# A change to a kernel

A Trainium2 kernel in Tile. Each change is traced through the code before it is run; then its result is given, and at the end why.

## The inputs

From the reference program:

~~~python
D_MODEL = 1024
BATCH = 1
SEQ = 256
DEPTH = 2
HEAD_DIM = 64
ROPE_THETA = 10000.0
A_HEADS = 8
A_CONFIGS = ((128, 1), (512, 4), (2048, 16))
B_HEADS = 8
B_KV_HEADS = 2
B_WINDOW = 128
C_HEADS = 8
IDX_HEADS = 8
IDX_DIM = 64
TOPK_MAX = 256
QUERY_BLOCK = 128
BAND_BLOCK = 128
D_FF = 2816
LN_EPS = 1e-5
DN_ALPHA = (2 * DEPTH) ** 0.25
DN_BETA = (8 * DEPTH) ** -0.25
A_W = A_HEADS * HEAD_DIM
B_QW = B_HEADS * HEAD_DIM
B_KW = B_KV_HEADS * HEAD_DIM
C_W = C_HEADS * HEAD_DIM
IN_SIZES = (A_W, A_W, A_W,
            B_QW, B_KW, B_KW,
            C_W, HEAD_DIM, HEAD_DIM,
            IDX_HEADS * IDX_DIM, IDX_DIM, IDX_HEADS,
            D_MODEL, D_MODEL, D_MODEL)
D_IN = sum(IN_SIZES)
D_ATTN = D_MODEL // 2
ATTN_HEADS = D_ATTN // HEAD_DIM
Q_BLOCK = 128
D_CONV = D_MODEL // 4
CONV_K = 3
D_POOL = D_MODEL // 4
POOL_WINDOWS = (2, 4, 8, 16)
POOL_GROUPS = len(POOL_WINDOWS)
POOL_GROUP_DIM = D_POOL // POOL_GROUPS
POOL_OUT_DIM = D_MODEL // POOL_GROUPS
def setup_inputs(seed=0):
    out = dict(first_inputs(seed))
    for name, value in second_inputs(seed + 1).items():
        if name != "x":
            out[name + "_2"] = value
    return out
def setup_inputs(seed=0):
    import zlib
    import numpy as np
    out = dict(_drawn_inputs(seed))
    spreads = {}
    factors = {'sink_b': 8.0, 'q_norm_g_2': 8.0, 'k_norm_g_2': 8.0, 'norm_ffn_g_2': 2.988}
    for name, (base, spread) in spreads.items():
        noise = np.random.default_rng([zlib.crc32(name.encode()), seed]).standard_normal(out[name].shape)
        drawn = base * np.exp(spread * noise) if base else spread * noise
        out[name] = __import__('jax').numpy.asarray(drawn.astype(out[name].dtype))
    for name, factor in factors.items():
        out[name] = (out[name] * factor).astype(out[name].dtype)
    return out
~~~

## The kernel

This version passes the check below. Parts that the changes do not touch are left out, as marked.

~~~python
# ... lines 1 to 3 stand in the diff
import concourse.bass as bass
import concourse.tile as tile
from concourse import mybir
from concourse._compat import with_exitstack
F32 = mybir.dt.float32
F32R = mybir.dt.float32r
I32 = mybir.dt.int32
AF = mybir.ActivationFunctionType
OP = mybir.AluOpType
AX = mybir.AxisListType
PSUM = bass.MemoryType.PSUM
S, D, DEPTH, DFF = 256, 1024, 2, 2816
NU = DFF // 256
HD = 64
ALPHA = (2 * DEPTH) ** 0.25
BIG = 1e30
_SZ = (512, 512, 512, 512, 128, 128, 512, 64, 64, 512, 64, 8, 1024, 1024, 1024)
_OFF = np.concatenate([[0], np.cumsum(_SZ)])
(QA, KA, VA, QB, KB, VB, QC, KC, VC, QI, KI, WI, GA, GB, GC) = _OFF[:15]
GQA_ORDER = [0, 4, 1, 5, 2, 6, 3, 7]
# ... lines 24 to 31 stand in the diff
    j = np.arange(128)[None, :]
    c[:, C_ID:C_ID + 128] = i == j
    pos = j - i
    def mult(dist):
        return ((dist >= 0) & (dist <= 128)).astype(np.float32) + \
# ... lines 37 to 47 stand in the diff
    c[:, C_PC + 128:C_PC + 256] = np.where(i - j >= 0, 0, BIG)
    c[:, C_U:C_U + 128] = i <= j
    c[:, C_U + 128:C_U + 256] = 1
    c[:, C_INV:C_INV + 32] = (10000.0 ** (-np.arange(0, 64, 2) / 64)).astype(np.float32)
# ... lines 52 to 59 left out
def slab_cols(w):
    n = w.shape[1] // 512
    return w.reshape(4, 2, 128, n, 512).transpose(3, 0, 2, 1, 4).reshape(n, 4, 128, 1024)
def slab_halves(w):
    m = w.shape[0] // 256
# ... lines 65 to 73 stand in the diff
    x = a["x"].reshape(S, D)
    o["x"] = x.reshape(2, 128, D)
    o["xt"] = x.T.reshape(8, 128, 2, 128).transpose(2, 1, 0, 3)
    o["pos"] = a["positions"].astype(np.int32).reshape(2, 128).T
    for l in range(DEPTH):
# ... lines 79 to 82 left out
        qb = w[:, QB:QB + 512].reshape(D, 8, HD)[:, GQA_ORDER].reshape(D, 512)
# ... lines 84 to 86 left out
        sm = np.concatenate([w[:, KC:KC + 64], w[:, KI:KI + 64], w[:, KB:KB + 128],
# ... lines 88 to 119 left out
def block_kernel(ctx: ExitStack, tc: tile.TileContext, I, out, stages=ALL):
    nc = tc.nc
    V, A, T, G = nc.vector, nc.scalar, nc.tensor, nc.gpsimd
    cpool = ctx.enter_context(tc.tile_pool(name="consts", bufs=1))
    wpool = ctx.enter_context(tc.tile_pool(name="weights", bufs=1))
    pages = ctx.enter_context(tc.tile_pool(name="pages", bufs=1))
    tmp = ctx.enter_context(tc.tile_pool(name="tmp", bufs=1))
# ... lines 127 to 130 left out
    def page(tag, shape, dt=F32, name="pg"):
        return pages.tile(shape, dt, tag=tag, bufs=BUFS[tag], name=name)
    def bank(tag):
        return psum.tile([128, 512], F32, tag=tag, bufs=BANKS[tag], name=tag)
    def small(n, dt=F32, name="sm", bufs=4):
        return tmp.tile([128, n], dt, tag=f"{name}{n}", bufs=bufs, name=name)
    def bcast(row, n, parts=128):
# ... lines 138 to 140 left out
    def split(dst_h, dst_l, src):
        A.activation(dst_h, src, AF.Copy)
        V.tensor_sub(dst_l, src, dst_h.bitcast(F32))
    def slab(src, n=1024):
        raw = wpool.tile([128, 1024], F32, tag="raw", bufs=NRAW, name="raw")
        nc.sync.dma_start(raw[:, :n], src)
        wh = wpool.tile([128, 1024], F32R, tag="wh", bufs=NSLOT, name="wh")
# ... lines 148 to 163 stand in the diff
    cw = cpool.tile([128, DEPTH * 6], F32, name="cw")
    qkg = cpool.tile([128, DEPTH * 2], F32, name="qkg")
    sink = cpool.tile([128, DEPTH * 8], F32, name="sink")
# ... lines 167 to 179 stand in the diff
        xt = page("qk", [128, 4, 128], name="xt")
        nc.sync.dma_start(xt, I["xt"][t][:, 4 * h:4 * h + 4])
        sl = (slice(None), slice(4 * h, 4 * h + 4), slice(t * 128, t * 128 + 128))
        split(XH[sl], XL[sl], xt)
# ... lines 184 to 200 left out
    def rope_tables():
# ... lines 202 to 206 left out
        parts, rest = [], two_pi
        for _ in range(3):
# ... lines 209 to 213 left out
        for t in range(2):
            rt = tmp.tile([128, 4, 64], F32, tag="sm", bufs=4, name="rt")
            a, kq, b, sc = rt[:, 0, :32], rt[:, 0, 32:], rt[:, 1], rt[:, 2]
# ... lines 217 to 227 left out
            A.activation(sc, b, AF.Sin)
            for v, f in ((0, 1.0), (1, -0.125)):
                V.tensor_scalar(RT[:, v, t, 0, :32], sc[:, :32], f, None, op0=OP.mult)
                V.tensor_scalar(RT[:, v, t, 0, 32:], sc[:, :32], f, None, op0=OP.mult)
                V.tensor_scalar(RT[:, v, t, 1, :32], sc[:, 32:], -f, None, op0=OP.mult)
# ... lines 233 to 239 stand in the diff
    HALVES = (slice(0, 512), slice(512, 1024))
    def mean_var(st):
        mv = small(2, name="mv")
        V.bn_aggr(mv, st.rearrange("p (a b) -> p a b", a=2))
        return mv
    def add_stats(t, O, c):
# ... lines 246 to 258 left out
    def rms_norm(t, mv, g):
        if mv is None:
            st = small(12, name="st")
            for i, hs in enumerate(HALVES):
                V.bn_stats(st[:, i * 6:i * 6 + 6], X[t][:, hs])
            mv = mean_var(st)
        h = page("o", [128, D], name="h")
        ve = small(1, name="ve")
        V.scalar_tensor_tensor(ve, mv[:, 0:1], mv[:, 0:1], mv[:, 1:2], op0=OP.mult, op1=OP.add)
        r = rsqrt(ve, 1, 1e-6)
# ... lines 269 to 281 stand in the diff
        rows = []
        for s in srcs:
            r = page(tag, [128, D], name="lnrow")
            nc.sync.dma_start(r, bcast(s, D))
            rows.append(r)
        return rows
# ... lines 288 to 311 stand in the diff
                f = order[2 * j + i]
                for k in range(8):
# ... lines 314 to 322 stand in the diff
            h = tmp.tile([128, 2, 256], F32, tag="ropb", bufs=2, name="h")
            def evac(j, p):
                th = tmp.tile([128, 256], F32, tag="pt", bufs=2, name="th")
                A.activation(th, p[:, :256], AF.Tanh, scale=0.5)
# ... lines 327 to 332 stand in the diff
                if kk == 0:
                    O[t, n] = bank(("s", "pt")[t])
                s = slice(t * 128, t * 128 + 128)
                mm3(O[t, n], (H[u][:, 0, k, s], H[u][:, 1, k, s]),
# ... lines 337 to 343 left out
        else:
# ... lines 345 to 347 left out
            w += [slab(w_in[0][s]) for s in range(1, 4)]
            load_xt(1, 0)
            load_xt(1, 1)
# ... lines 351 to 373 stand in the diff
                            out_mm(v, t, w, n)
        W = {u: out_slabs(u) for u in range(NU - TAIL, NU)}
        for t in range(2):
            for n in range(2):
                for u in range(NU - TAIL, NU):
                    out_mm(u, t, W[u], n)
# ... lines 380 to 516 stand in the diff
            a = a[:, :nh * 64].rearrange("p (h d) -> p h d", h=nh)
            b = b[:, :nh * 64].rearrange("p (h d) -> p h d", h=nh)
            tab = RT[:, v, t]
            V.tensor_tensor(a, p, tab[:, 0:1, :].to_broadcast([128, nh, 64]), op=OP.mult)
            V.tensor_tensor(b[:, :, :32], p[:, :, 32:],
                            tab[:, 1:2, :32].to_broadcast([128, nh, 32]), op=OP.mult)
            V.tensor_tensor(b[:, :, 32:], p[:, :, :32],
                            tab[:, 1:2, 32:].to_broadcast([128, nh, 32]), op=OP.mult)
            return a, b
        def rope_t(src, v, name):
            tr = page("qk", [128, 4, S], name=name)
# ... lines 528 to 534 stand in the diff
                b = (h % 2) * 64
                T.matmul(p, q[b:b + 64, h // 2, t * 128:t * 128 + 128],
                         k[b:b + 64, kslot(h), 0:128 * (t + 1)], start=True, stop=True)
            return f
        def kpen(c):
            return lambda t: K[:, c + 128:c + 256] if t == 0 else K[:, c:c + 256]
        ks = tmp.tile([128, 3, S], F32, tag="ks", bufs=1, name="ks")
        wi = small(16, name="wi", bufs=2)
        def evac_small(t, p):
            a, b = rope(p[:, :256].rearrange("p (h d) -> p h d", h=4), t, 0, 4)
            r = tmp.tile([128, 6, 64], F32, tag="sm", bufs=4, name="rsm")
            V.tensor_tensor(r[:, :4].rearrange("p (h c) d -> p h c d", c=2),
# ... lines 547 to 604 stand in the diff
            def evac(t, p):
                qs = tmp.tile([128, 8, 64], F32, tag="ropb", bufs=2, name="qs")
                A.activation(qs, p.rearrange("p (h d) -> p h d", h=8), AF.Copy)
                sq = tmp.tile([128, 8, 64], F32, tag="ropa", bufs=2, name="sq")
                A.activation(sq, qs, AF.Square)
                ss = small(8, name="ss")
                V.tensor_reduce(ss, sq, axis=AX.X, op=OP.add)
# ... lines 612 to 618 stand in the diff
        nc.sync.dma_start(wf, I[f"w2_f_{l}"])
        wfh = tmp.tile([128, 64], F32R, tag="wfh", bufs=1, name="wfh")
        wfl = tmp.tile([128, 64], F32R, tag="wfl", bufs=1, name="wfl")
# ... lines 622 to 624 left out
        for hb in range(2):
            nc.sync.dma_start(pws[hb * 64:hb * 64 + 64, 1], bcast(I[f"pool_s_{l}"][hb], 512, 64))
        V.tensor_tensor(pws[:, 0], pws[:, 0], pws[:, 1], op=OP.mult)
        pwp = page("op", [128, 2, 512], F32R, name="pwp")
        split(pwp[:, 0], pwp[:, 1], pws[:, 0])
# ... lines 630 to 661 stand in the diff
            n = 128 * (t + 1)
            T.matmul(p, qt[b:b + 64, h // 2, t * 128:t * 128 + 128],
# ... lines 664 to 669 stand in the diff
        project_t(w[3], lambda j, p: A.activation((z3, cb)[j], pairs(p), AF.Copy))
        def evac_c(j, p):
# ... lines 672 to 683 left out
        V.tensor_tensor(cv, cv, cb, op=OP.mult)
        cvp = page("op", [128, 2, 2, S], F32R, name="cvp")
# ... lines 686 to 700 left out
        for b in range(2):
            V.scalar_tensor_tensor(s2[:, b, 16:], s2[:, b, 16:], K[:, C_WIN + b:C_WIN + b + 1],
                                   u[:, b, 16:], op0=OP.mult, op1=OP.subtract)
# ... lines 704 to 717 stand in the diff
                r = slice(hb * 64, hb * 64 + 64)
                c = slice(n * 256, n * 256 + 256)
                for t in range(2):
                    ts = slice(t * 128, t * 128 + 128)
# ... lines 722 to 731 stand in the diff
        load_consts()
        setup()
    kind0, l0 = stages[0]
    if kind0 not in ("f1", "f2"):
        load_k()
        started()
# ... lines 738 to 744 stand in the diff
                load_xt(t, h)
    for i, (kind, l) in enumerate(stages):
        last = i + 1 == len(stages)
        row = None if last else rms_row(*stages[i + 1])
        first = kind in ("f1", "m1", "f2")
        srcs = []
        if first:
# ... lines 752 to 762 stand in the diff
            else:
                for h, hs in enumerate(HALVES):
                    V.scalar_tensor_tensor(X[t][:, hs], O[h], c, X[t][:, hs],
# ... lines 766 to 769 left out
            if first:
                layer_norm(t, mv, 1e-5 / ALPHA ** 2, rows[0], rows[1])
                mv = None
            if last:
# ... lines 774 to 791 stand in the diff
    nc = _bacc.Bacc("TRN2", target_bir_lowering=False, num_devices=1)
    arrays, aps = {}, {}
    for name, a in layout(inputs).items():
        arrays[f"in_{name}_dram"] = a
        aps[name] = nc.dram_tensor(f"in_{name}_dram", a.shape, mybir.dt.from_np(a.dtype),
                                   kind="ExternalInput").ap()
# ... lines 798 to 802 left out
~~~

## The check

Each version is built for the chip and then run in the instruction-level simulator with its race detector on. The run must end, and the outputs must be finite and agree with the reference within bounds. A version can fail by a data race, a semaphore race, a deadlock, NaN or inf, wrong values, a read of memory that it has not written, or a refusal by the build. The simulator fills memory that was never written with NaN and refuses most reads of bytes that still belong to an earlier tile. Tile gives a tile its slot at its first write; tiles of one tag take their slots in the order in which the code first writes them, while other ready work may be reordered; a deadlock over slots is found when the kernel is built. The race detector takes semaphore waits and drains, with what follows from them, as order. Queue order serves between TensorE's matmuls and transposes, except in the row-tile case below; on another engine it does not order a compute instruction's write after an earlier compute instruction's read, whatever the distance. It also counts as data races, when nothing orders them, two engines on one PSUM bank and 32-partition quadrant, reads included; two matmuls from different row tiles of one tiling mode into one bank and quadrant; and two Pool instructions in which different Q7 cores both read or both write the same 16 partitions, the cores being counted from each operand's start partition. A wait on an engine's compute instruction covers its earlier compute instructions. Most reads of SBUF or PSUM bytes last written under another tensor's name are refused, padding included.

## Change 1, to the kernel above

~~~diff
--- before.py
+++ after.py
@@ -1,3 +1,4 @@
+import heapq
 import math
 from contextlib import ExitStack
 import numpy as np
@@ -24,8 +25,8 @@
 _SZ2 = (512, 512, 512, 8, 256, 256, 256, 256, 3072)
 _OFF2 = np.concatenate([[0], np.cumsum(_SZ2)])
 (Q2, K2, V2, F2, CX2, CB2, CC2, PX2, G2) = _OFF2[:9]
-C_ID, C_PA, C_MU, C_PB, C_PC, C_U, C_INV, C_WIN, C_WT, C_END = np.cumsum(
-    [0, 128, 256, 384, 256, 256, 256, 32, 2, 32])
+C_ID, C_PA, C_PB, C_PC, C_U, C_INV, C_WIN, C_WT, C_END = np.cumsum(
+    [0, 128, 256, 256, 256, 256, 32, 2, 32])
 def shape_consts():
     c = np.zeros((128, C_END), np.float32)
     i = np.arange(128)[:, None]
@@ -37,11 +38,8 @@
             ((dist >= 0) & (dist <= 512) & (dist % 4 == 0)) + \
             ((dist >= 0) & (dist <= 2048) & (dist % 16 == 0))
     off, diag = mult(i + 128 - j), mult(i - j)
-    c[:, C_PA:C_PA + 128] = np.where(off == 0, BIG, 0)
-    c[:, C_PA + 128:C_PA + 256] = np.where(diag == 0, BIG, 0)
-    c[:, C_MU:C_MU + 128] = diag.T
-    c[:, C_MU + 128:C_MU + 256] = off.T
-    c[:, C_MU + 256:C_MU + 384] = diag.T
+    for n, m in enumerate((off, diag)):
+        c[:, C_PA + n * 128:C_PA + n * 128 + 128] = np.where(m == 0, BIG, -np.log(np.maximum(m, 1.0)))
     c[:, C_PB:C_PB + 128] = np.where(i + 128 - j <= 127, 0, BIG)
     c[:, C_PB + 128:C_PB + 256] = np.where(i - j >= 0, 0, BIG)
     c[:, C_PC:C_PC + 128] = 0
@@ -65,9 +63,14 @@
     return w.reshape(m, 2, 128, 2, 512).transpose(3, 0, 2, 1, 4).reshape(2, m, 128, 1024)
 def slab_rows(w):
     return w.reshape(-1, 128, 1024)
+def slab_blocks(w):
+    n = w.shape[1] // 512
+    return w.reshape(8, 128, n, 4, 128).transpose(2, 3, 1, 0, 4).reshape(n, 4, 128, 1024)
 def ffn_in_cols(w):
-    w = w.reshape(1024, 2, NU, 256).transpose(0, 2, 1, 3).reshape(1024, 2 * DFF)
-    return slab_cols(w)
+    w = w.reshape(1024, 2, NU, 2, 128)
+    a = w[:, :, :2].transpose(0, 2, 1, 3, 4).reshape(1024, 2 * 512)
+    b = w[:, :, 2:].transpose(0, 2, 3, 1, 4).reshape(1024, (NU - 2) * 512)
+    return np.concatenate([slab_cols(a), slab_blocks(b)])
 def layout(inp):
     a = {k: np.asarray(v) for k, v in inp.items()}
     o = {}
@@ -148,16 +151,38 @@
         wl = wpool.tile([128, 1024], F32R, tag="wl", bufs=NSLOT, name="wl")
         split(wh[:, :n], wl[:, :n], raw[:, :n])
         return wh, wl
+    ctx.enter_context(tc.manual_schedule(engines={mybir.EngineType.PE}))
+    clock, waiting, running = [0.0, 0], [], []
+    def later(ns, fn):
+        clock[1] += 1
+        heapq.heappush(waiting, (clock[0] + ns, clock[1], fn))
+    def step(f):
+        running.append(f)
+        f()
+        running.pop()
+    def spend(ns):
+        clock[0] += ns
+        if not running:
+            while waiting and waiting[0][0] <= clock[0]:
+                step(heapq.heappop(waiting)[2])
+    def until(done):
+        while not done():
+            assert waiting
+            due, _, f = heapq.heappop(waiting)
+            clock[0] = max(clock[0], due)
+            step(f)
     def mm3(p, x, w, start, stop):
         T.matmul(p, x[0], w[0], start=start, stop=False)
         T.matmul(p, x[0], w[1], start=False, stop=False)
         T.matmul(p, x[1], w[0], start=False, stop=stop)
+        spend(3 * (p.free_size() / 2.4 + 13.5))
     def mm3_t(p, w, x, start, stop):
         T.matmul(p, w[0], x[0], start=start, stop=False)
         T.matmul(p, w[1], x[0], start=False, stop=False)
         T.matmul(p, w[0], x[1], start=False, stop=stop)
-    XH = cpool.tile([128, 8, S], F32R, name="xh")
-    XL = cpool.tile([128, 8, S], F32R, name="xl")
+        spend(360)
+    XP = cpool.tile([128, 8, 2, S], F32R, name="xp")
+    XH, XL = XP[:, :, 0], XP[:, :, 1]
     X = [cpool.tile([128, D], F32, name=f"x{t}") for t in range(2)]
     K = cpool.tile([128, C_END], F32, name="k")
     ident = K[:, C_ID:C_ID + 128]
@@ -167,13 +192,11 @@
     nsink = cpool.tile([128, DEPTH * 8], F32, name="nsink")
     fb = cpool.tile([8, DEPTH], F32, name="fb")
     RT = cpool.tile([128, 2, 2, 2, 64], F32, name="rt")
-    VX = cpool.tile([128, 2, 8, 65], F32, name="vx")
-    VS = cpool.tile([128, 2, 3, 65], F32, name="vs")
+    VX = cpool.tile([128, 2, 8, 64], F32, name="vx")
+    VS = cpool.tile([128, 2, 3, 64], F32, name="vs")
     CR = cpool.tile([128, S], F32R, name="cr")
     SEL = cpool.tile([128, 8], F32R, name="sel")
     mhalf = cpool.tile([128, 8], F32, name="mhalf")
-    G.memset(VX[:, :, :, 64:65], 1.0)
-    G.memset(VS[:, :, :, 64:65], 1.0)
     G.memset(mhalf, -0.5)
     G.memset(CR.bitcast(F32), 0.0)
     def load_xt(t, h):
@@ -233,7 +256,7 @@
                 V.tensor_scalar(RT[:, v, t, 1, 32:], sc[:, 32:], f, None, op0=OP.mult)
     def rsqrt(v, n, eps):
         y = small(n, name="rsy")
-        G.tensor_scalar(y, v, eps, None, op0=OP.add)
+        V.tensor_scalar(y, v, eps, None, op0=OP.add)
         r = small(n, name="rsr")
         G.tensor_tensor(r, y, mhalf[:, :n], op=OP.pow)
         return r
@@ -269,13 +292,21 @@
         for hs in HALVES:
             V.scalar_tensor_tensor(h[:, hs], X[t][:, hs], r, g[:, hs], op0=OP.mult, op1=OP.mult)
         return h
-    def to_xt(t, src):
-        for r in range(2):
-            p = bank("tp" if r == 0 else ("s", "pt")[t])
-            for k in range(4):
-                T.transpose(p[:, k * 128:(k + 1) * 128], src(4 * r + k), ident)
-            sl = (slice(None), slice(4 * r, 4 * r + 4), slice(t * 128, t * 128 + 128))
-            split(XH[sl], XL[sl], p.rearrange("p (k n) -> p k n", k=4))
+    missing = set()
+    def to_xt(t, src, delay):
+        def f():
+            for r in range(2):
+                p = bank("tp" if r == 0 else ("s", "pt")[t])
+                for k in range(4):
+                    T.transpose(p[:, k * 128:(k + 1) * 128], src(4 * r + k), ident)
+                    spend(109)
+                sl = (slice(None), slice(4 * r, 4 * r + 4), slice(t * 128, t * 128 + 128))
+                split(XH[sl], XL[sl], p.rearrange("p (k n) -> p k n", k=4))
+            missing.discard(t)
+        missing.add(t)
+        later(delay, f)
+    def have(*ts):
+        until(lambda: not any(t in missing for t in ts))
     def blocks(x):
         return lambda k: x[:, k * 128:k * 128 + 128]
     def norm_rows(srcs, tag="gate"):
@@ -288,24 +319,21 @@
     def xs(k, t):
         s = slice(t * 128, t * 128 + 128)
         return XH[:, k, s], XL[:, k, s]
-    late = []
-    def flush():
-        while late:
-            late.pop(0)()
     def projects(*jobs, ws=None):
         if ws is None:
             ws = [[slab(src[s], 2 * n) for s in range(4)] for src, _, n in jobs]
         for t in range(2):
+            have(t)
             for w, (_, evac, n) in zip(ws, jobs):
                 p = bank("acc")
                 for k in range(8):
                     c = slice((k % 2) * n, (k % 2) * n + n)
                     mm3(p[:, :n], xs(k, t), (w[k // 2][0][:, c], w[k // 2][1][:, c]),
                         k == 0, k == 7)
-                flush()
                 evac(t, p)
     def project_t(src, evac, order=(0, 1, 2, 3)):
         w = [slab(src[s]) for s in range(4)]
+        have(0, 1)
         for j in range(2):
             p = bank("acc")
             for i in range(2):
@@ -314,9 +342,8 @@
                     c = slice((k % 2) * 512 + f * 128, (k % 2) * 512 + f * 128 + 128)
                     mm3_t(p[:, i * 256:i * 256 + 256], (w[k // 2][0][:, c], w[k // 2][1][:, c]),
                           (XH[:, k, :], XL[:, k, :]), k == 0, k == 7)
-            flush()
             evac(j, p)
-    def ffn(w_in, w_out, finish, started=None):
+    def ffn(w_in, w_out, finish, prepare, started=None):
         O, H = {}, {}
         TAIL = 3
         def swish():
@@ -327,6 +354,30 @@
                 V.scalar_tensor_tensor(h[:, j], th, 1.0, p[:, :256], op0=OP.add, op1=OP.mult)
                 V.tensor_tensor(h[:, j], h[:, j], p[:, 256:], op=OP.mult)
             return h, evac
+        def swish_t(src):
+            have(0, 1)
+            h = tmp.tile([128, 2, 256], F32, tag="ropb", bufs=2, name="h")
+            for j in range(2):
+                gu = tmp.tile([128, 2, 256], F32, tag="ropa", bufs=2, name="gu")
+                for i in range(2):
+                    w = slab(src[2 * j + i])
+                    p = bank("acc")
+                    for k in range(8):
+                        c = slice(k * 128, k * 128 + 128)
+                        T.matmul(p, w[0][:, c], XP[:, k].rearrange("p a n -> p (a n)"),
+                                 start=k == 0, stop=False, skip_group_check=True)
+                        T.matmul(p[:, 256:], w[1][:, c], XH[:, k], start=False, stop=k == 7,
+                                 skip_group_check=True)
+                        spend(353)
+                    A.activation(gu[:, i], p[:, 256:], AF.Copy)
+                    V.tensor_tensor(gu[:, i], p[:, :256], gu[:, i], op=OP.add)
+                    if i == 0:
+                        th = tmp.tile([128, 256], F32, tag="pt", bufs=2, name="th")
+                        A.activation(th, gu[:, 0], AF.Tanh, scale=0.5)
+                        V.scalar_tensor_tensor(h[:, j], th, 1.0, gu[:, 0], op0=OP.add, op1=OP.mult)
+                    else:
+                        V.tensor_tensor(h[:, j], h[:, j], gu[:, 1], op=OP.mult)
+            return h
         def out_mm(u, t, w, n):
             for k in range(2):
                 kk = 2 * u + k
@@ -351,23 +402,28 @@
             projects(jobs[0], ws=[w])
             projects(jobs[1])
             load_k()
-        for u in range(2):
+        def h_transposes(u):
             h = pair[u][0]
             p = bank("tp").rearrange("p (b t n) -> p b t n", b=2, t=2)
             for t in range(2):
                 for b in range(2):
                     T.transpose(p[:, b, t, :], h[:, t, b * 128:b * 128 + 128], ident)
+                    spend(109)
             H[u] = page("op", [128, 2, 2, S], F32R, name="ht")
             split(H[u][:, 0], H[u][:, 1], p.rearrange("p b t n -> p b (t n)"))
+        later(1000, lambda: h_transposes(0))
+        later(5000, lambda: h_transposes(1))
         for u in range(2, NU):
-            if u == 6 and started is not None:
-                started()
-            h, evac = swish()
-            project_t(w_in[u], evac, (0, 2, 1, 3))
+            if u == 6:
+                if started is not None:
+                    started()
+                prepare()
+            h = swish_t(w_in[u])
             H[u] = page("op", [128, 2, 2, S], F32R, name="ht")
             split(H[u][:, 0], H[u][:, 1], h)
             for v in ((0, 1) if u == 2 else (u - 1,)):
                 if v < NU - TAIL:
+                    until(lambda: v in H)
                     w = out_slabs(v)
                     for t in range(2):
                         for n in range(2):
@@ -380,137 +436,132 @@
             finish(t, [O[t, 0], O[t, 1]])
     def cols(t):
         return slice(0, 128) if t == 0 else slice(128, 384)
-    def attend(heads, o, vt, vi, pen, mult=None, sinks=None):
-        SM, MN, PV = {}, {}, {}
-        def scores(h):
-            pr, hb = divmod(h, 2)
-            if hb == 0:
-                MN[pr] = small(4, name="mn")
-            s = bank("s")
-            sm = tmp.tile([128, 384], F32, tag="sm", bufs=4, name="smx")
-            SM[h] = sm
+    def attend(heads, vt, vi, pen, period, sinks=None, finished=None):
+        parts = [page("op", [128, 4, S], F32R, name=n) for n in ("oh", "ol")]
+        def scores(pr):
+            if pr < 3:
+                later(period, lambda: scores(pr + 1))
+            s, sm = [], []
+            for hb in range(2):
+                s.append(bank("s"))
+                sm.append(tmp.tile([128, 386], F32, tag="sm", bufs=4, name="smx"))
             for t in range(2):
-                heads(h, t, s[:, cols(t)])
-            for t in range(2):
-                mn = MN[pr][:, 2 * hb + t:2 * hb + t + 1]
-                V.tensor_tensor_reduce(
-                    out=sm[:, cols(t)], in0=s[:, cols(t)], in1=pen(t), scale=1.0,
-                    scalar=3e38 if sinks is None else sinks[1][:, h:h + 1],
-                    op0=OP.add, op1=OP.min, accum_out=mn)
-                A.activation(sm[:, cols(t)], sm[:, cols(t)], AF.Exp, bias=mn, scale=-1.0)
-        def values(h):
-            pr, hb = divmod(h, 2)
-            sm = SM.pop(h)
-            pt = bank("pt")
-            for b in range(3):
-                T.transpose(pt[:, b * 128:b * 128 + 128], sm[:, b * 128:b * 128 + 128], ident)
-            pts = tmp.tile([128, 384], F32, tag="pt", bufs=2, name="pts")
-            if mult is None:
-                A.activation(pts, pt[:, :384], AF.Copy)
-            else:
-                V.tensor_tensor(pts, pt[:, :384], mult, op=OP.mult)
-            if hb == 0:
-                PV[pr] = bank("tp")[:, :260].rearrange("p (h t d) -> p h t d", h=2, t=2)
-            pv, v = PV[pr], vi(h)
-            T.matmul(pv[:, hb, 0], pts[:, 0:128], vt[:, 0, v, :], start=True, stop=True)
-            T.matmul(pv[:, hb, 1], pts[:, 128:256], vt[:, 0, v, :], start=True, stop=False)
-            T.matmul(pv[:, hb, 1], pts[:, 256:384], vt[:, 1, v, :], start=False, stop=True)
-        def normalise(pr):
-            pv, mns = PV.pop(pr), MN.pop(pr)
-            den = small(4, name="den").rearrange("p (h t) -> p h t", h=2)
-            if sinks is None:
-                V.reciprocal(den, pv[:, :, :, 64])
-            else:
-                es = small(4, name="es")
                 for hb in range(2):
-                    h = 2 * pr + hb
-                    A.activation(es[:, 2 * hb:2 * hb + 2], mns[:, 2 * hb:2 * hb + 2], AF.Exp,
-                                 bias=sinks[0][:, h:h + 1], scale=1.0)
-                V.tensor_tensor(den, pv[:, :, :, 64], es.rearrange("p (h t) -> p h t", h=2),
-                                op=OP.add)
-                V.reciprocal(den, den)
-            V.tensor_tensor(o[:, :, 2 * pr:2 * pr + 2, :].rearrange("p t h d -> p h t d"),
-                            pv[:, :, :, :64],
-                            den[:, :, :, None].to_broadcast([128, 2, 2, 64]), op=OP.mult)
+                    heads(2 * pr + hb, t, s[hb][:, cols(t)])
+            spend(700)
+            mn, den = small(4, name="mn"), small(4, name="den")
+            for hb in range(2):
+                h = 2 * pr + hb
+                if sinks is not None:
+                    V.tensor_copy(sm[hb][:, 128:386:257], sinks[:, h:h + 1].to_broadcast([128, 2]))
+                for t in range(2):
+                    i, c = 2 * hb + t, 129 * t
+                    n = 128 * (t + 1)
+                    V.tensor_tensor_reduce(
+                        out=sm[hb][:, c:c + n], in0=s[hb][:, cols(t)], in1=pen(t), scale=1.0,
+                        scalar=3e38 if sinks is None else sinks[:, h:h + 1],
+                        op0=OP.add, op1=OP.min, accum_out=mn[:, i:i + 1])
+                    if sinks is not None:
+                        n += 1
+                    A.activation(sm[hb][:, c:c + n], sm[hb][:, c:c + n], AF.Exp,
+                                 bias=mn[:, i:i + 1], scale=-1.0, accum_out=den[:, i:i + 1])
+            r = small(4, name="den")
+            V.reciprocal(r, den)
+            for hb in range(2):
+                for t in range(2):
+                    i, c = 2 * hb + t, slice(129 * t, 129 * t + 128 * (t + 1))
+                    A.activation(sm[hb][:, c], sm[hb][:, c], AF.Copy, scale=r[:, i:i + 1])
+            later(7500, lambda: weights(pr, sm))
+        def weights(pr, sm):
+            ps = []
+            for hb in range(2):
+                p = bank("pt")
+                for b, c in enumerate((0, 129, 257)):
+                    T.transpose(p[:, b * 128:b * 128 + 128], sm[hb][:, c:c + 128], ident)
+                    spend(109)
+                pts = tmp.tile([128, 384], F32, tag="pt", bufs=2, name="pts")
+                A.activation(pts, p[:, :384], AF.Copy)
+                ps.append(pts)
+            later(2000, lambda: values(pr, ps))
+        def values(pr, ps):
+            p = bank("tp")
+            for b in range(2):
+                for hb in range(2):
+                    v = vt[:, b, vi(2 * pr + hb), :]
+                    rows = slice(hb * 64, hb * 64 + 64)
+                    if b == 0:
+                        T.matmul(p[rows, 0:256], v, ps[hb][:, 0:256], start=True, stop=False,
+                                 skip_group_check=True)
+                    else:
+                        T.matmul(p[rows, 128:256], v, ps[hb][:, 256:384], start=False, stop=True,
+                                 skip_group_check=True)
+            spend(700)
+            split(parts[0][:, pr], parts[1][:, pr], p[:, :256])
+            if pr == 3:
+                finished()
         scores(0)
-        for h in range(8):
-            if h < 7:
-                scores(h + 1)
-            values(h)
-            if h % 2:
-                normalise(h // 2)
-    def o_parts(o):
-        oh, ol = (page("op", [128, 4, S], F32R, name=n) for n in ("oh", "ol"))
-        for t in range(2):
-            p = bank("tp")
-            for k in range(4):
-                T.transpose(p[:, k * 128:k * 128 + 128],
-                            o[:, t, 2 * k:2 * k + 2, :].rearrange("p h d -> p (h d)"), ident)
-            s = slice(t * 128, t * 128 + 128)
-            split(oh[:, :, s], ol[:, :, s], p.rearrange("p (k n) -> p k n", k=4))
-        return oh, ol
+        return parts
     def head_transposes(dst, t, src, n=4, scale=None):
         q = bank("tp")
         for k in range(n):
             T.transpose(q[:, k * 128:k * 128 + 128],
                         src[:, 2 * k:2 * k + 2, :].rearrange("p h d -> p (h d)"), ident)
+            spend(109)
         A.activation(dst[:, :, t * 128:t * 128 + 128],
                      q[:, :n * 128].rearrange("p (k n) -> p k n", k=n), AF.Copy,
                      **({} if scale is None else {"scale": scale}))
     def value_job(src):
         return (src, lambda t, p: A.activation(
-            VX[:, t, :, :64], p.rearrange("p (h d) -> p h d", h=8), AF.Copy), 512)
-    def project_both(src, evac):
+            VX[:, t], p.rearrange("p (h d) -> p h d", h=8), AF.Copy), 512)
+    def gates(src, tag):
         w = [slab(src[s]) for s in range(4)]
+        have(0, 1)
+        g = page(tag, [128, 2, 512], name="gate")
         p = [bank("acc") for _ in range(2)]
-        for k in range(8):
-            c = slice((k % 2) * 512, (k % 2) * 512 + 512)
-            for t in range(2):
+        for t, k in [(0, 0), (0, 1)] + [(t, k - t * 2) for k in range(2, 10) for t in range(2)]:
+            if k < 8:
+                c = slice((k % 2) * 512, (k % 2) * 512 + 512)
                 mm3(p[t], xs(k, t), (w[k // 2][0][:, c], w[k // 2][1][:, c]), k == 0, k == 7)
-        flush()
-        for t in range(2):
-            evac(t, p[t])
-    def gates(srcs):
-        gt = [page("gate", [128, 2, 512], name="gate") for _ in range(2)]
-        for n in range(2):
-            project_both(srcs[n], lambda t, p: A.activation(gt[n][:, t], p, AF.Tanh, scale=0.5))
-        return gt
-    def merge(g, p, m, first):
-        if first:
-            V.scalar_tensor_tensor(m, g, 1.0, p, op0=OP.add, op1=OP.mult)
+                if k == 7:
+                    A.activation(g[:, t], p[t], AF.Tanh, scale=0.5)
+        return g
+    def merge(g, p, m):
+        if m is None:
+            V.scalar_tensor_tensor(g, g, 1.0, p, op0=OP.add, op1=OP.mult)
         else:
             y = tmp.tile([128, 512], F32, tag="ropa", bufs=2, name="gm")
             if len(p.shape) == 3:
                 y = y.rearrange("p (a n) -> p a n", a=p.shape[1])
             V.scalar_tensor_tensor(y, g, 1.0, p, op0=OP.add, op1=OP.mult)
             V.tensor_tensor(m, m, y, op=OP.add)
-    def branch(srcs, slabs, parts, M, first):
-        gt = gates(srcs)
-        for n in range(2):
-            w = [slab(slabs[n, s]) for s in range(slabs.shape[1])]
-            last = 2 * len(w) - 1
-            for t in range(2):
+    def branch(g, slabs, parts, M):
+        w = [[slab(slabs[n, s]) for s in range(slabs.shape[1])] for n in range(2)]
+        last = 2 * len(w[0]) - 1
+        for t in range(2):
+            ts = slice(t * 128, t * 128 + 128)
+            for n in range(2):
                 p = bank("acc")
-                ts = slice(t * 128, t * 128 + 128)
                 for k in range(last + 1):
                     c = slice((k % 2) * 512, (k % 2) * 512 + 512)
                     mm3(p, (parts[0][:, k, ts], parts[1][:, k, ts]),
-                        (w[k // 2][0][:, c], w[k // 2][1][:, c]), k == 0, k == last)
-                merge(gt[n][:, t], p, M[n][:, t], first)
+                        (w[n][k // 2][0][:, c], w[n][k // 2][1][:, c]), k == 0, k == last)
+                merge(g[n][:, t], p, None if M is None else M[n][:, t])
     def out_project(src, M, finish):
+        for t in range(2):
+            to_xt(t, lambda k, t=t: M[k // 4][:, t, (k % 4) * 128:(k % 4) * 128 + 128], 2500 * t)
         w = [slab(src[s]) for s in range(8)]
         for t in range(2):
-            to_xt(t, lambda k: M[k // 4][:, t, (k % 4) * 128:(k % 4) * 128 + 128])
+            have(t)
             O = [bank(("s", "pt")[t]) for _ in range(2)]
-            for ks in ((0, 6), (6, 8)) if t == 0 else ((0, 8),):
-                for n, c in enumerate(HALVES):
-                    for k in range(*ks):
-                        mm3(O[n], xs(k, t), (w[k][0][:, c], w[k][1][:, c]), k == 0, k == 7)
+            for n, c in enumerate(HALVES):
+                for k in range(8):
+                    mm3(O[n], xs(k, t), (w[k][0][:, c], w[k][1][:, c]), k == 0, k == 7)
             finish(t, O)
-    def new_merged():
-        return [page("m", [128, 2, 512], name="merged") for _ in range(2)]
-    def mixer1(l, finish):
+    def mixer1(l, finish, prepare):
         w = I[f"w_in_{l}"]
+        ready = set()
+        def need(name):
+            until(lambda: name in ready)
         def rope(p, t, v, nh):
             a = tmp.tile([128, 512], F32, tag="ropa", bufs=2, name="ropa")
             b = tmp.tile([128, 512], F32, tag="ropb", bufs=2, name="ropb")
@@ -528,7 +579,9 @@
             def evac(t, p):
                 a, b = rope(p.rearrange("p (h d) -> p h d", h=8), t, v, 8)
                 V.tensor_tensor(a, a, b, op=OP.add)
-                head_transposes(tr, t, a)
+                later(4500, lambda: head_transposes(tr, t, a))
+                if t == 1:
+                    later(4600, lambda: ready.add(name))
             return tr, (src, evac, 512)
         def logits(q, k, kslot):
             def f(h, t, p):
@@ -547,58 +600,86 @@
                             a[:, :2, None, :].to_broadcast([128, 2, 2, 64]),
                             b[:, :2, None, :].to_broadcast([128, 2, 2, 64]), op=OP.add)
             V.tensor_tensor(r[:, 4:], a[:, 2:], b[:, 2:], op=OP.add)
-            A.activation(VS[:, t, :, :64], p[:, 256:448].rearrange("p (h d) -> p h d", h=3), AF.Copy)
+            A.activation(VS[:, t], p[:, 256:448].rearrange("p (h d) -> p h d", h=3), AF.Copy)
             A.activation(wi[:, t * 8:t * 8 + 8], p[:, 448:456], AF.Copy)
-            head_transposes(ks, t, r, 3)
+            later(5000, lambda: head_transposes(ks, t, r, 3))
+            if t == 1:
+                later(5100, lambda: ready.add("ks"))
         qi, qi_job = rope_t(w[0], 0, "qi")
         projects(qi_job, (I[f"w_sm_{l}"], evac_small, 456))
         ilog = logits(qi, ks, lambda h: 1)
         sc = tmp.tile([128, 384], F32, tag="score", bufs=1, name="score")
         for t in range(2):
             V.tensor_scalar(sc[:, cols(t)], kpen(C_PC)(t), -1.0, None, op0=OP.mult)
-        for h in range(8):
-            s = bank("s")
-            rl = tmp.tile([128, 384], F32, tag="sm", bufs=4, name="rl")
+        def index(pr):
+            s = [bank("s") for _ in range(2)]
             for t in range(2):
-                ilog(h, t, s[:, cols(t)])
-            A.activation(rl, s[:, :384], AF.Relu)
+                for hb in range(2):
+                    ilog(2 * pr + hb, t, s[hb][:, cols(t)])
+            spend(700)
+            for hb in range(2):
+                h = 2 * pr + hb
+                rl = tmp.tile([128, 386], F32, tag="sm", bufs=4, name="rl")
+                A.activation(rl[:, :384], s[hb][:, :384], AF.Relu)
+                for t in range(2):
+                    V.scalar_tensor_tensor(sc[:, cols(t)], rl[:, cols(t)],
+                                           wi[:, t * 8 + h:t * 8 + h + 1], sc[:, cols(t)],
+                                           op0=OP.mult, op1=OP.add)
+            if pr < 3:
+                later(8000, lambda: index(pr + 1))
+            else:
+                later(8000, lambda: top(0))
+        def top(r):
+            if r < 8:
+                for t in range(2):
+                    m8 = small(8, name="m8")
+                    V.max(m8, sc[:, cols(t)])
+                    V.match_replace(sc[:, cols(t)], m8, sc[:, cols(t)], -3e38)
+                later(6000, lambda: top(r + 1))
+                return
+            V.tensor_scalar(sc, sc, -2e38, BIG, op0=OP.is_gt, op1=OP.mult)
             for t in range(2):
-                V.scalar_tensor_tensor(sc[:, cols(t)], rl[:, cols(t)],
-                                       wi[:, t * 8 + h:t * 8 + h + 1], sc[:, cols(t)],
-                                       op0=OP.mult, op1=OP.add)
+                V.tensor_tensor(sc[:, cols(t)], sc[:, cols(t)], kpen(C_PC)(t), op=OP.add)
+            ready.add("top")
+        later(9000, lambda: index(0))
+        ka, job = rope_t(w[3], 0, "ka")
+        projects(job)
         qa, job = rope_t(w[2], 1, "qa")
         projects(job)
-        ka, job = rope_t(w[3], 0, "ka")
-        projects(job)
         projects(value_job(w[4]))
+        PERIOD = 9500
+        P = {}
+        def attend_a():
+            need("qa")
+            P["a"] = attend(logits(qa, ka, lambda h: h // 2), VX, lambda h: h, kpen(C_PA), PERIOD,
+                            finished=lambda: ready.add("a"))
+            later(4 * PERIOD, attend_b)
+        def attend_b():
+            P["b"] = attend(logits(qb, ks, lambda h: 2), VS, lambda h: 1 + h % 2, kpen(C_PB), PERIOD,
+                            sinks=nsink[:, l * 8:l * 8 + 8], finished=lambda: ready.add("b"))
+            later(4 * PERIOD, attend_c)
+        def attend_c():
+            P["c"] = attend(logits(qc, ks, lambda h: 0), VS, lambda h: 0, lambda t: sc[:, cols(t)],
+                            PERIOD, finished=lambda: ready.add("c"))
+        later(5500, attend_a)
+        br = I[f"w_br_{l}"]
         qb, job = rope_t(w[5], 1, "qb")
         projects(job)
+        ga = [gates(w[6], "m")]
         qc, job = rope_t(w[1], 1, "qc")
         projects(job)
-        oa = page("o", [128, 2, 8, 64], name="oa")
-        attend(logits(qa, ka, lambda h: h // 2), oa, VX, lambda h: h, kpen(C_PA),
-               mult=K[:, C_MU:C_MU + 384])
-        oap = o_parts(oa)
-        for r in range(8):
-            for t in range(2):
-                m8 = small(8, name="m8")
-                V.max(m8, sc[:, cols(t)])
-                V.match_replace(sc[:, cols(t)], m8, sc[:, cols(t)], -3e38)
-        V.tensor_scalar(sc, sc, -2e38, BIG, op0=OP.is_gt, op1=OP.mult)
-        for t in range(2):
-            V.tensor_tensor(sc[:, cols(t)], sc[:, cols(t)], kpen(C_PC)(t), op=OP.add)
-        ob = page("o", [128, 2, 8, 64], name="ob")
-        attend(logits(qb, ks, lambda h: 2), ob, VS, lambda h: 1 + h % 2, kpen(C_PB),
-               sinks=(sink[:, l * 8:l * 8 + 8], nsink[:, l * 8:l * 8 + 8]))
-        obp = o_parts(ob)
-        oc = page("o", [128, 2, 8, 64], name="oc")
-        attend(logits(qc, ks, lambda h: 0), oc, VS, lambda h: 0, lambda t: sc[:, cols(t)])
-        ocp = o_parts(oc)
-        M = new_merged()
-        for i, parts in enumerate((oap, obp, ocp)):
-            branch((w[6 + 2 * i], w[7 + 2 * i]), I[f"w_br_{l}"][i], parts, M, i == 0)
-        out_project(I[f"w_out_{l}"], M, finish)
-    def mixer2(l, finish):
+        ga.append(gates(w[7], "m"))
+        gb = [gates(w[8 + n], "gate") for n in range(2)]
+        need("a")
+        branch(ga, br[0], P["a"], None)
+        gc = [gates(w[10 + n], "o") for n in range(2)]
+        need("b")
+        branch(gb, br[1], P["b"], ga)
+        prepare()
+        need("c")
+        branch(gc, br[2], P["c"], ga)
+        out_project(I[f"w_out_{l}"], ga, finish)
+    def mixer2(l, finish, prepare):
         w = I[f"w2_in_{l}"]
         def qk(src, which, name):
             tr = page("qk", [128, 4, S], name=name)
@@ -612,7 +693,7 @@
                 V.tensor_scalar(ss, ss, 1.0 / HD, None, op0=OP.mult)
                 r = rsqrt(ss, 8, 1e-6)
                 V.tensor_tensor(qs, qs, r[:, :, None].to_broadcast([128, 8, 64]), op=OP.mult)
-                late.append(lambda: head_transposes(
+                later(5000, lambda: head_transposes(
                     tr, t, qs, scale=qkg[:, 2 * l + which:2 * l + which + 1]))
             return tr, (src, evac, 512)
         wf = tmp.tile([128, 64], F32, tag="sm", bufs=4, name="wf")
@@ -630,32 +711,42 @@
         kt, k_job = qk(w[0], 1, "kt")
         qt, q_job = qk(w[1], 0, "qt")
         projects(k_job, q_job)
-        fl = bank("tp")[0:8, :S]
-        for k in range(8):
-            c = slice(k * 8, k * 8 + 8)
-            mm3_t(fl, (wfh[:, c], wfl[:, c]), (XH[:, k, :], XL[:, k, :]), k == 0, k == 7)
-        ft = tmp.tile([8, S], F32, tag="sm", bufs=4, name="ft")
-        A.activation(ft, fl, AF.Identity, bias=fb[:, l:l + 1])
-        zt = bank("tp")
-        for t in range(2):
-            T.transpose(zt[:, t * 8:t * 8 + 8], ft[:, t * 128:t * 128 + 128], ident[0:8, 0:8])
-        z = small(16, name="z", bufs=1)
-        V.tensor_copy(z, zt[:, :16])
-        e = small(16, name="e", bufs=1)
-        V.tensor_scalar(e, z, -1.0, None, op0=OP.mult)
-        V.tensor_tensor(e, e, z, op=OP.min)
-        A.activation(e, e, AF.Exp)
-        A.activation(e, e, AF.Ln, bias=1.0)
-        lf = small(16, name="lf", bufs=1)
-        V.tensor_scalar(z, z, 0.0, None, op0=OP.min)
-        V.tensor_tensor(lf, z, e, op=OP.subtract)
-        cs = bank("tp")
-        T.matmul(cs[0:8, :S], lf[:, 0:8], K[:, C_U:C_U + 256], start=True, stop=False,
-                 skip_group_check=True)
-        T.matmul(cs[0:8, 128:256], lf[:, 8:16], K[:, C_U:C_U + 128], start=False, stop=True,
-                 skip_group_check=True)
-        for r in (0, 64):
-            split(CR[r:r + 8], CR[r + 32:r + 40], cs[0:8, :S])
+        ready = set()
+        def forget():
+            have(0, 1)
+            fl = bank("tp")[0:8, :S]
+            for k in range(8):
+                c = slice(k * 8, k * 8 + 8)
+                mm3_t(fl, (wfh[:, c], wfl[:, c]), (XH[:, k, :], XL[:, k, :]), k == 0, k == 7)
+            ft = tmp.tile([128, 386], F32, tag="sm", bufs=4, name="ft")[0:8, :S]
+            A.activation(ft, fl, AF.Identity, bias=fb[:, l:l + 1])
+            later(2000, lambda: log_sigmoid(ft))
+        def log_sigmoid(ft):
+            zt = bank("tp")
+            for t in range(2):
+                T.transpose(zt[:, t * 8:t * 8 + 8], ft[:, t * 128:t * 128 + 128], ident[0:8, 0:8])
+            z = small(16, name="z", bufs=1)
+            V.tensor_copy(z, zt[:, :16])
+            e = small(16, name="e", bufs=1)
+            V.tensor_scalar(e, z, -1.0, None, op0=OP.mult)
+            V.tensor_tensor(e, e, z, op=OP.min)
+            A.activation(e, e, AF.Exp)
+            A.activation(e, e, AF.Ln, bias=1.0)
+            lf = small(16, name="lf", bufs=1)
+            V.tensor_scalar(z, z, 0.0, None, op0=OP.min)
+            V.tensor_tensor(lf, z, e, op=OP.subtract)
+            later(8000, lambda: sums(lf))
+        def sums(lf):
+            cs = bank("tp")
+            T.matmul(cs[0:8, :S], lf[:, 0:8], K[:, C_U:C_U + 256], start=True, stop=False,
+                     skip_group_check=True)
+            T.matmul(cs[0:8, 128:256], lf[:, 8:16], K[:, C_U:C_U + 128], start=False, stop=True,
+                     skip_group_check=True)
+            spend(700)
+            for r in (0, 64):
+                split(CR[r:r + 8], CR[r + 32:r + 40], cs[0:8, :S])
+            later(2000, lambda: ready.add("f"))
+        later(7000, forget)
         projects(value_job(w[2]))
         def logits(h, t, p):
             b = (h % 2) * 64
@@ -664,6 +755,13 @@
                      kt[b:b + 64, h // 2, 0:n], start=True, stop=False)
             T.matmul(p, SEL[b:b + 64, h:h + 1].to_broadcast([64, 128]), CR[b:b + 64, 0:n],
                      start=False, stop=True)
+        P = {}
+        def attend_all():
+            until(lambda: "f" in ready)
+            P["o"] = attend(logits, VX, lambda h: h, lambda t: K[:, C_PC + 128:C_PC + 256]
+                            if t == 0 else K[:, C_PC:C_PC + 256], 8000,
+                            finished=lambda: ready.add("o"))
+        later(12000, attend_all)
         zb = page("qk", [128, 2, 2, S], name="zb")
         uv = page("qk", [128, 2, 2, S], name="uv")
         z3, cb, u, cv = zb[:, 0], zb[:, 1], uv[:, 0], uv[:, 1]
@@ -704,14 +802,9 @@
             V.tensor_tensor(s2[:, b, :16], s2[:, b, :16],
                             K[:, C_WT + b * 16:C_WT + b * 16 + 16], op=OP.mult)
             V.tensor_tensor(s2[:, b, :16], s2[:, b, :16], u[:, b, :16], op=OP.subtract)
-        ddp = page("op", [128, 2, 2, S], F32R, name="ddp")
+        ddp = page("gate", [128, 2, 2, S], F32R, name="ddp")
         split(ddp[:, 0], ddp[:, 1], s2)
-        o = page("o", [128, 2, 8, 64], name="o")
-        attend(logits, o, VX, lambda h: h,
-               lambda t: K[:, C_PC + 128:C_PC + 256] if t == 0 else K[:, C_PC:C_PC + 256])
-        op = o_parts(o)
-        M = new_merged()
-        gt = gates((w[9], w[10]))
+        gt = [gates(w[9 + n], "m") for n in range(2)]
         for n in range(2):
             for hb in range(2):
                 p = pairs(bank("acc"))
@@ -722,10 +815,14 @@
                     mm3(p[:, t], (ddp[r, 0, n, ts], ddp[r, 1, n, ts]),
                         (pwp[r, 0, c], pwp[r, 1, c]), True, True)
                 h = slice(hb * 256, hb * 256 + 256)
-                merge(gt[n][:, :, h], p, M[n][:, :, h], True)
-        branch((w[7], w[8]), I[f"w2_conv_{l}"], (cvp[:, 0], cvp[:, 1]), M, False)
-        branch((w[5], w[6]), I[f"w2_attn_{l}"], op, M, False)
-        out_project(I[f"w2_o_{l}"], M, finish)
+                merge(gt[n][:, :, h], p, None)
+        gv = [gates(w[7 + n], "gate") for n in range(2)]
+        branch(gv, I[f"w2_conv_{l}"], (cvp[:, 0], cvp[:, 1]), gt)
+        gv = [gates(w[5 + n], "o") for n in range(2)]
+        prepare()
+        until(lambda: "o" in ready)
+        branch(gv, I[f"w2_attn_{l}"], P["o"], gt)
+        out_project(I[f"w2_o_{l}"], gt, finish)
     def rms_row(kind, l):
         return I["rms_g"][2 * l + (kind == "g2")] if kind in ("m2", "g2") else None
     def started():
@@ -738,7 +835,7 @@
     if rms_row(kind0, l0) is not None:
         (g,) = norm_rows([rms_row(kind0, l0)], "m")
         for t in range(2):
-            to_xt(t, blocks(rms_norm(t, None, g)))
+            to_xt(t, blocks(rms_norm(t, None, g)), 0)
     elif kind0 == "m1":
         for t in range(2):
             for h in range(2):
@@ -752,11 +849,11 @@
             j = l * 3 + ("f1", "m1", "f2").index(kind)
             srcs = [I["ln_g"][j], I["ln_b"][j]]
         rows = []
+        def prepare():
+            rows.extend(norm_rows(srcs))
+            if row is not None:
+                rows.extend(norm_rows([row], "m" if first else "gate"))
         def finish(t, O):
-            if not rows:
-                rows.extend(norm_rows(srcs))
-                if row is not None:
-                    rows.extend(norm_rows([row], "m"))
             c = {"f1": 0.25 / ALPHA, "f2": 0.25 / ALPHA, "m1": 0.5 / ALPHA}.get(kind, 0.5)
             if first or row is not None:
                 mv = add_stats(t, O, c)
@@ -774,18 +871,18 @@
                 for hs in HALVES:
                     nc.sync.dma_start(out[t, :, hs], X[t][:, hs])
             elif row is not None:
-                to_xt(t, blocks(rms_norm(t, mv, rows[-1])))
+                to_xt(t, blocks(rms_norm(t, mv, rows[-1])), 7500 if first else 6500)
             else:
-                to_xt(t, blocks(X[t]))
+                to_xt(t, blocks(X[t]), 6200)
         if kind in ("f1", "f2"):
-            ffn(I[f"ffn{kind[1]}_in_{l}"], I[f"ffn{kind[1]}_out_{l}"], finish,
+            ffn(I[f"ffn{kind[1]}_in_{l}"], I[f"ffn{kind[1]}_out_{l}"], finish, prepare,
                 started if i == 0 else None)
         elif kind == "m1":
-            mixer1(l, finish)
+            mixer1(l, finish, prepare)
         elif kind == "m2":
-            mixer2(l, finish)
+            mixer2(l, finish, prepare)
         else:
-            ffn(I[f"w2_ffn_in_{l}"], I[f"w2_ffn_out_{l}"], finish)
+            ffn(I[f"w2_ffn_in_{l}"], I[f"w2_ffn_out_{l}"], finish, prepare)
 def kernel(**inputs):
     import concourse.bacc as _bacc
     from concourse.bass_utils import run_bass_kernel_spmd as _run
~~~

### Trace

1. Hunks, in order.
- `heapq` is imported.
- `C_MU` is dropped; `C_PA` now holds `-log(mult)`.
- `slab_blocks` and a reordered `ffn_in_cols` are added.
- PE is scheduled by hand. `later/step/spend/until` run a heap of deferred closures.
- XH and XL become views of `XP`. VX and VS lose their ones column.
- `rsqrt` moves its add to V.
- `to_xt` is deferred, guarded by `missing`/`have`.
- `swish_t` handles u>=2; `h_transposes` is deferred.
- `attend` is rewritten: tags sm, pt, op; banks s, pt, tp.
- Gates move to tags m, gate, o. `ddp` goes to gate. `prepare` loads the norm rows early.

2. Constants. Nine names meet nine sums: C_ID 0, C_PA 128, C_PB 384, C_PC 640, C_U 896, C_INV 1152, C_WIN 1184, C_WT 1186, C_END 1218. `kpen` takes `c+128:c+256` for t=0 (diag) and `c:c+256` for t=1 (off, diag). The loop writes off at n=0 and diag at n=1, so the order matches. The scores are negated logits (rope factor -0.125), so exp(mn - s + log m) = m·exp(mn - s), which is what the old multiplication gave.

3. FFN layout. `a` orders columns u, gate/up, 256, as the first two `swish` jobs read them. `b` orders u, j, gate/up, 128. `slab_blocks` yields block 2j+i, partition = row within chunk k, columns k*128. `swish_t` reads `src[2*j+i]` and `c = k*128`. Agreement holds.

4. `swish_t` arithmetic. The first matmul writes 512 columns: wh·xh and wh·xl. The second adds wl·xh at 256:. The only `start` is k=0 on the full bank, so the later adds find their bits set. A copies the right half to `gu`, then V adds the left half while reading that `gu`. The two accesses to one bank are ordered by the data dependency on `gu[:, i]`.

5. Could the ropb tag (2 slots) block at u=2, with pair h0 and h1 still live? The first write of h(2) follows eight `spend(353)` = 2824 ns, and `h_transposes(0)` is due at 1000, so its PE instructions stand earlier. h(3) comes after more than 11 µs, and `h_transposes(1)` is due at 5000. `until(lambda: v in H)` covers the rest.

6. Closures. `later(4500, lambda: head_transposes(tr, t, a))` captures locals of one `evac` call; `scores` captures its parameter `pr`; `out_project` binds `t=t`. None sees a loop variable change.

7. ropa slots in mixer1. One 512-column projection spends 24·(213.3+13.5) ≈ 5443 ns and the transposes are due 4500 after the evacuation, so they stand before the next `evac`. With the 456-column job (4884 ns) they also precede it. No PE instruction waits on a tile whose slot a later PE instruction must free.

8. Readiness without a `need`. Time from the end of the small projection: ks transposes due 5000, `index(0)` due 9000, so ks comes first in heap order. index(3) is at about 33 µs and the last `top` at about 33+56 = 89 µs. `attend_a` is at about 38 µs (three projections plus 5500), `attend_c` 76 µs later at about 114 µs. Each chain slips by about a microsecond or a little more per link, so `sc` is finished before `attend_c` reads it. The heap pops by due time even under `until`, so jumps do not swap them. qb and qc are also projected well before `attend_b` and `attend_c`.

9. qk tag. qi now lives until index(3), alongside ka and qa. qc's first write comes after the value job, qb and a gate, beyond index(3). BUFS is left out, but four slots, which the old live set needed, suffice.

10. `attend`, first trip. sm is 386 wide: t=0 at 0:128, t=1 at 129:385, sinks at 128 and 385 (`128:386:257`). Exp covers n+1 columns only with sinks, so unwritten columns are not read. The sink term exp(mn - nsink) equals the old `es`. Transposes read 0, 129 and 257, 128 columns each. All of `den` is written before `V.reciprocal`.

11. Row tiles. `heads` uses partitions 0:64 for hb=0 and 64:128 for hb=1. Do the two row tiles meet in a bank? `s[hb]` gives each its own bank, and a bank's next tile waits for its readers. Mixer2's CR matmul uses the same `b`, thus the same row tile.

12. `values`. Output rows 0:64 and 64:128 of one tp bank, K=128 for both: one row range, two column tiles. The Trainium skill's PSUM page says `first_mm` clears bits only in the quadrants written, so hb=1's start leaves hb=0 intact; b=1 then accumulates on 128:256. `ps` 0:256 is key block 0 for both t, 256:384 block 1 for t=1. The result is already transposed, row hb*64+d, as `branch` consumes it.

13. Rotation of sm (4) and pt (2). weights(pr) is due about 8200 after scores(pr) begins, before scores(pr+1) at 9500. values(pr), about 10.9 µs, precedes weights(pr+1) at 17.7. Mixer2's period of 8000 puts scores(1) at 8000 and weights(0) at 8200: scores(1) takes slots 3 and 4, and scores(2) at 16000 needs slots freed by weights(0), already issued. At a→b, scores b0 (38.7) needs a2's slots, freed near 27.

14. Mixer2. `forget` is due after the q transposes. `attend_all` runs `until "f"` first, which pops forget, log_sigmoid, sums in order. VX is evacuated before `attend_all` issues its values. `until "o"` precedes the branch that uses P["o"].

15. Pages. ga takes two m, gb two gate, gc two o; `prepare` comes after `branch(gb)` has issued, so the gate rows wait only on earlier work. In mixer2 ddp, gv0, gv1 and the norm row rotate through gate with readers always earlier. BUFS["o"] is left out; gc needs two live, which the printed lines do not settle. op needs fewer pages in mixer2 than before (four against five).

16. `to_xt`. `have` guards every printed XH reader. In `out_project`, to_xt(1) is issued during O[0] with tp and pt, whose earlier users are evacuated. finish(0)'s deferred transposes write token half 0 while O[1] reads half 1.

17. Gates loop: t=0 gets k 0..7, t=1 gets k 0..7; indices 8 and 9 are skipped. Each Tanh follows its own k=7.

18. Weighing. No printed line gives a certain fault. The riskiest new access is the two-half `values` accumulation in one tp bank, closed by the disjoint quadrants and the shared K=128 row range; next is `sc` read by `attend_c` on timing alone, closed by the 25 µs margin. Residual risk is a slot deadlock from hidden BUFS or a builder rule. The forecast is a pass.

Verdict before the run: it passes the check (chance of passing: 77 in 100).

### Result

The version passed the check. It also gave the right result on a Trainium2 chip.

## Why change 1 passed

A near version deadlocked:

~~~text
DeadlockException: Deadlock detected!
Tile ddp_12102 (needed by I-12103, InstActivation from kernel.py::145) is waiting for a slot of tag 'op' of pool 'pages' (bufs=4); all of that tag's slots are held by cvp_12078, oh_11869, ol_11870, pwp_11390.
Tile lnrow_12764 (needed by I-12765, InstDMACopy from kernel.py::312) is waiting for a slot of tag 'm' of pool 'pages' (bufs=2); all of that tag's slots are held by gate_12129, gate_12300.
[cut]
~~~

From that version to this one:

~~~diff
--- before.py
+++ after.py
@@ -197,4 +197,6 @@
     CR = cpool.tile([128, S], F32R, name="cr")
     SEL = cpool.tile([128, 8], F32R, name="sel")
+    mhalf = cpool.tile([128, 8], F32, name="mhalf")
+    G.memset(mhalf, -0.5)
     G.memset(CR.bitcast(F32), 0.0)
     def load_xt(t, h):
@@ -254,6 +256,8 @@
                 V.tensor_scalar(RT[:, v, t, 1, 32:], sc[:, 32:], f, None, op0=OP.mult)
     def rsqrt(v, n, eps):
+        y = small(n, name="rsy")
+        V.tensor_scalar(y, v, eps, None, op0=OP.add)
         r = small(n, name="rsr")
-        V.tensor_scalar(r, v, eps, -0.5, op0=OP.add, op1=OP.pow)
+        G.tensor_tensor(r, y, mhalf[:, :n], op=OP.pow)
         return r
     HALVES = (slice(0, 512), slice(512, 1024))
@@ -799,5 +803,5 @@
                             K[:, C_WT + b * 16:C_WT + b * 16 + 16], op=OP.mult)
             V.tensor_tensor(s2[:, b, :16], s2[:, b, :16], u[:, b, :16], op=OP.subtract)
-        ddp = page("op", [128, 2, 2, S], F32R, name="ddp")
+        ddp = page("gate", [128, 2, 2, S], F32R, name="ddp")
         split(ddp[:, 0], ddp[:, 1], s2)
         gt = [gates(w[9 + n], "m") for n in range(2)]
@@ -849,5 +853,5 @@
             rows.extend(norm_rows(srcs))
             if row is not None:
-                rows.extend(norm_rows([row], "m"))
+                rows.extend(norm_rows([row], "m" if first else "gate"))
         def finish(t, O):
             c = {"f1": 0.25 / ALPHA, "f2": 0.25 / ALPHA, "m1": 0.5 / ALPHA}.get(kind, 0.5)
~~~

The tightest place is the page tags of `mixer2` under a fixed TensorE order. `attend` now takes `oh` and `ol` from tag `op` before `ddp` is written, and `pwp` and `cvp` are live as well.

In the near version `ddp` was a fifth live page of `op`, and the message gives `bufs=4`, held by `cvp`, `oh`, `ol`, `pwp`. `pwp` is freed by the pool matmuls, which read `ddp`. `cvp`, `oh` and `ol` are freed by branches ordered after those matmuls. That is a cycle. `ddp = page("gate", ...)` leaves exactly four in `op`.

The second wait is for tag `m`, `bufs=2`, held by the two gates. They serve as the sum until `out_project`, while `prepare()` asks for the norm row before the last branch. `"m" if first else "gate"` removes that demand; whether it alone would deadlock is not run.

The old kernel also had five `op` pages, but wrote `ddp` before `oh` and `ol`, with TensorE not held to code order; likely the pool matmuls could run and free slots.

The rule, slots given at first write in code order, comes from the check's text; the counts come from the message. The `rsqrt` lines have no part in this message.

The trace in hindsight. No step that bears on the verdict proves false. One clause of step 14 is wrong without harm: `forget` is due at 7000, inside the value job of about 10.9 µs, so it is popped before `attend_all` is even queued, not by its `until`; the order it states holds. Step 15 decided it: "four against five" for `op` recounts correctly as `pwp`, `cvp`, `oh`, `ol` against those plus `ddp`, and it places `ddp` and the norm row in `gate`. It did not follow the cycle that a fifth page would close, nor the gates holding both `m` slots through `out_project`; step 18 named the `values` bank as riskiest instead.

Step 8's slip "per link" is an estimate; 33, 89 and 114 µs recount. Steps 9 and 15 lean on left-out slot counts. The message gives `op` 4 and `m` 2; the pass settles the doubt over `o`, `qk` and `gate` slots, as no deadlock was found.

To carry over. When attention is started early under a fixed TensorE order, list for each page tag the tiles alive together, in first-write order, and check that no tile waits for a slot that only a later matmul needing that tile would free.
